# A change to a kernel

A Trainium2 kernel in raw Bass. Each change is traced through the code before it is run; then its result is given, and at the end why.

## The inputs

From the reference program:

~~~python
D_MODEL = 1024
BATCH = 1
SEQ = 512
DEPTH = 1
N_META = 16
BLOCK = 128
WINDOW = 128
HEAD_DIM = 64
A_HEADS = D_MODEL // 256
A_V_DIM = 2 * HEAD_DIM
A_WIDTH = A_HEADS * A_V_DIM
B_HEADS = D_MODEL // 128
B_KV_HEADS = max(1, B_HEADS // 4)
B_GROUP = B_HEADS // B_KV_HEADS
B_WIDTH = B_HEADS * HEAD_DIM
D_FF = -(-8 * D_MODEL // (3 * 256)) * 256
EPS = 1e-6
QA_W = A_HEADS * 2 * HEAD_DIM
KA_W = A_HEADS * 2 * HEAD_DIM
VA_W = A_WIDTH
QB_W = B_WIDTH
KB_W = B_KV_HEADS * HEAD_DIM
VB_W = B_KV_HEADS * HEAD_DIM
GATE_W = D_MODEL
PROJ_W = QA_W + KA_W + VA_W + QB_W + KB_W + VB_W + 2 * GATE_W
DEPTH_2 = 2
N_A_LAYERS = (DEPTH_2 + 1) // 2
N_C_LAYERS = DEPTH_2 // 2
D_FF_2 = 4 * D_MODEL
NEG = -1e30
CONV_WIDTH = D_MODEL // 2
CONV_GROUPS = 8
CONV_K = 3
MLA_HEADS = 8
MLA_NOPE = 64
MLA_ROPE = 32
MLA_V = 64
MLA_KV_RANK = 256
MLA_Q_RANK = 3 * MLA_KV_RANK
ROPE_THETA = 10000.0
MLA_Q_BLOCK = 128
A_IN = 3 * CONV_WIDTH + MLA_Q_RANK + MLA_KV_RANK + MLA_ROPE
NSA_HEADS = 16
def setup_inputs(seed=0):
    out = dict(first_inputs(seed))
    for name, value in second_inputs(seed + 1).items():
        if name != "x":
            out[name + "_2"] = value
    return out
def setup_inputs(seed=0):
    import zlib
    import numpy as np
    out = dict(_drawn_inputs(seed))
    spreads = {}
    factors = {'subln_gain': 3.862,
     'sink_logits': 8.0,
     'a_q_norm_2': 8.0,
     'a_kv_norm_2': 4.289,
     'c_cmp_pe_k_2': 8.0}
    for name, (base, spread) in spreads.items():
        noise = np.random.default_rng([zlib.crc32(name.encode()), seed]).standard_normal(out[name].shape)
        drawn = base * np.exp(spread * noise) if base else spread * noise
        out[name] = __import__('jax').numpy.asarray(drawn.astype(out[name].dtype))
    for name, factor in factors.items():
        out[name] = (out[name] * factor).astype(out[name].dtype)
    return out
~~~

## The kernel

This version passes the check below. Parts that the changes do not touch are left out, as marked.

~~~python
from collections import defaultdict
from contextlib import ExitStack
import numpy as np
import concourse.bass as bass
from concourse import mybir
from concourse.alu_op_type import AluOpType as ALU
ACT = mybir.ActivationFunctionType
AX = mybir.AxisListType
F32 = mybir.dt.float32
F16 = mybir.dt.float16
BF16 = mybir.dt.bfloat16
P = 128
T = 512
NQ = T // P
M = 16
TM = T + M
D = 1024
KD = D // P
HD = 64
# ... lines 20 to 22 left out
KFF2 = FF2 // P
# ... lines 24 to 26 left out
NCMP = 31
NCP = 32
CL = 32
# ... lines 30 to 37 left out
LEADS = ("qa", "ffgu", "cv", "up0", "kvc", "up1")
# ... lines 39 to 44 left out
        self.name, self.kind, self.n, self.k, self.width, self.o0, self.tau0 = name, kind, n, k, width, o0, tau0
# ... lines 46 to 49 left out
class Plan:
    def __init__(self):
        self.st, self.order = {}, []
        self.o = self.tau = self.ms = 0
        self.out_ms, self.unit_ms, self.out_tau, self.marks = [], {}, [], set()
        for name, kind, n, k, width in STAGES:
# ... lines 56 to 70 left out
            else:
                for t in range(n):
                    for kk in range(k):
# ... lines 74 to 79 left out
                        if last:
                            self.out_ms.append(self.ms)
# ... lines 82 to 87 left out
        self.bank, self.before = [], []
# ... lines 89 to 120 left out
    def step(self, tau, width, last):
# ... lines 122 to 124 left out
            self.marks.add((tau, 0))
        if last:
            self.out_ms.append(self.ms)
            self.out_tau.append(tau)
            self.o += 1
        if ends:
            self.unit_ms[tau // TPU] = self.ms
        self.tau += width
STAGES = (
    [("qa", "T", 4, KD, 1), ("qb", "T", 4, KD, 1), ("ka", "T", 4, KD, 1), ("kb", "T", 1, KD, 1),
     ("va", "N", NQ, KD, 4), ("vb", "N", NQ, KD, 1)]
    + [x for n in range(KD) for x in ((f"mrg_ga{n}", "T", 1, KD, 1), (f"mrg_gb{n}", "T", 1, KD, 1),
                                      (f"mrg_a{n}", "T", 1, 4, 1), (f"mrg_b{n}", "T", 1, 4, 1))]
    + [("wo", "T", KD, KD, 1), ("ffgu", "T", 2 * KFF1, KD, 1), ("ffd", "T", KD, KFF1, 1),
       ("cv", "T", 12, KD, 1), ("ckv", "T", 2, KD, 1), ("kr", "T", 1, KD, 1), ("cq", "T", 6, KD, 1),
       ("kn", "T", 4, 2, 1), ("qr", "T", 2, 6, 1), ("qn", "T", 4, 6, 1), ("vm", "N", NQ, 2, 4),
       ("awo", "T", KD, KD, 1), ("up0", "T", KFF2, KD, 1), ("dn0", "T", KD, KFF2, 1),
       ("kvc", "T", 4, KD, 1), ("ks", "T", 2, KD, 1), ("kw", "T", 2, KD, 1), ("ck1", "T", 1, CL, 1), ("cv1", "T", 1, CL, 1),
       ("q2", "T", 8, KD, 1), ("ck2", "T", 1, 1, 1), ("cv2", "T", 1, 1, 1), ("gt", "N", NQ, KD, 1),
       ("vv", "N", NQ, KD, 4),
# ... lines 145 to 151 stand in the diff
SQUARES = [("x0", 8), ("x1", 8), ("x2", 8), ("xb", 8), ("ckv", 2), ("cq", 6), ("ma", 8), ("p1", 8),
           ("mb", 8), ("p2", 8), ("mc", 8), ("p3", 8), ("md", 8)]
NORM = {n: i for i, (n, _) in enumerate(SQUARES)}
DIRECT = ("x2", "ma", "mb", "mc", "md")
LAGGED = ("p1", "p2", "p3")
COPIED = {n: i for i, n in enumerate(n for n, _ in SQUARES if n not in DIRECT)}
PL = Plan()
def square_slots():
    slot, freed, last = [], [], {}
    for name, n in SQUARES:
        for k in range(n):
            x = k % (4 if name in LAGGED else 2)
            freed.append(last.get(x, 0))
            last[x] = len(slot) + 1
            slot.append(x)
    return slot, freed
SQ_SLOT, SQ_FREED = square_slots()
def whole_units(name):
    return -(-PL.st[name].tau0 // TPU) * TPU
CAUSAL_NAT = (((3, 0, 0, 4 * P),), ((2, 0, 0, 3 * P), (0, 3 * P, 0, P)), ((1, 0, 0, 2 * P),))
# ... lines 172 to 178 left out
KINDS = {k.name: k for k in (Kind("diff", 4, 1, 1, FULL, FULL, True, "ya"), Kind("win", 4, 1, 1, BAND, BAND, True, "yb"),
                             Kind("mla", 4, 1, 0, CAUSAL_NAT, CAUSAL_KEYS, False, "ymla"),
# ... lines 181 to 244 left out
        return t if t is not None and t.kind.name in ("diff", "win") else None
# ... lines 246 to 268 left out
                b = (own["nat"] + own["turn"]) % 3
            own[which] += 1
            table[key] = b
            free[which, key] = last.get(b)
            last[b] = done
        for _, _, c in r.pre:
            place(nat, c, ("nat", c + 1), "nat")
        for s in range(-r.ahead, r.n):
            nxt, t = r.at(s + r.ahead), r.turned(s)
            for i in range(r.steps(s)):
                if i == 1 and t is not None:
                    place(turn, t.lse, ("turn", t.lse + 1), "turn")
                if nxt is not None and i < len(nxt.nat):
                    place(nat, nxt.c + i, ("nat", nxt.c + i + 1), "nat")
    return nat, turn, free
RUNS = make_runs()
NAT_BANK, TURN_BANK, RING_FREE = make_rings()
ALL_SLOTS = [s for r in RUNS.values() for s in r.slots]
CHUNKS = {s.c + i: (s, i) for s in ALL_SLOTS for i in range(len(s.nat))}
UNITS = {s.u[i]: (s, i) for s in ALL_SLOTS for i in range(s.n_units)}
# ... lines 289 to 295 stand in the diff
KM0 = 32
KMW = KM0 + P
def nsa_head(j, half):
    return (2 * (j // 4) + half) * 4 + j % 4
def head_rows(half):
    return slice(half * HD, (half + 1) * HD)
def aux_part(half):
    return head_rows(1 - half)
def group_of(j, half):
    return 2 * (j // 4) + half
CONST = {}
def const_columns():
    p = np.arange(P)
    c = np.arange(3 * P)
    parts = []
    def put(name, a):
        a = np.asarray(a, np.float32).reshape(P, -1)
        at = sum(x.shape[1] for x in parts)
        CONST[name] = (at, at + a.shape[1])
        parts.append(a)
# ... lines 316 to 333 left out
    centre = starts + (CL - 1) / 2.0
    t = np.arange(T)
    ok = (starts + CL - 1)[None, :] <= t[:, None]
# ... lines 337 to 401 left out
def build_program(nc, x_in, stream, consts, params, aux, out):
    ctx = ExitStack()
    with ctx:
        def sb(name, shape, dt=F32):
            return ctx.enter_context(nc.sbuf_tensor(name, shape, dt))
        def sem(name):
            return ctx.enter_context(nc.semaphore(name))
# ... lines 409 to 411 left out
        X = sb("X", [P, KD, TM])
# ... lines 413 to 423 left out
        tmp = sb("tmp", [P, 4, T])
        src = sb("src", [P, 2, T])
# ... lines 426 to 455 left out
        def view(at, shape, dt=F32):
            n = int(np.prod(shape))
            cols = n if dt == F32 else (n + 1) // 2
            assert at + cols <= ARENA, (at, shape)
# ... lines 460 to 491 left out
        ffh, at = pair(0, [KFF2, T])
# ... lines 493 to 500 left out
        qr, at = view(at, [3, T])
# ... lines 502 to 514 left out
        kc1, at = view(at, [4, KCW], F16)
        kc2, at = view(at, [4, KCW], F16)
# ... lines 517 to 519 left out
        vcz = acc[:, 0:T].rearrange("p (a b) -> p a b", a=4)
# ... lines 521 to 535 left out
        def extra_values(t):
            if t.kind.name == "diff":
                return vmd[:, t.j, :]
            return vmw if t.kind.name == "win" else vcz[:, 2 * (t.j // 4) + t.j % 2, :]
# ... lines 540 to 548 left out
        def extra_passes(kind, tile):
# ... lines 550 to 554 left out
            return [(q1h[:, tile, :], kc1[:, g, :]), (q2h[:, tile, :], kc2[:, g, :])]
# ... lines 556 to 570 left out
            return lse_cols[:, :, a + n:a + n + 1].rearrange("p q o -> p o q")
        pS = ctx.enter_context(nc.psum_tensor("pS", [P, 4, 512], F32))
        pT = ctx.enter_context(nc.psum_tensor("pT", [P, 2, 512], F32))
        pO = ctx.enter_context(nc.psum_tensor("pO", [P, 2, 512], F32))
        x_loaded = [sem(f"x_loaded{k}") for k in range(KD)]
        par_loaded = sem("par_loaded")
        const_loaded = sem("const_loaded")
        table_loaded = sem("table_loaded")
        raw_loaded = [sem(f"raw_loaded{i}") for i in range(RAW)]
        basics_ready = sem("basics_ready")
        tables_ready = sem("tables_ready")
        hi_split = sem("hi_split")
        lo_split = sem("lo_split")
        mm_done = sem("mm_done")
        evicted = sem("evicted")
        computed = sem("computed")
        rhs_hi = sem("rhs_hi")
        rhs_ready = sem("rhs_ready")
        squared = sem("squared")
        sq_summed = sem("sq_summed")
# ... lines 591 to 596 stand in the diff
        dve_chain = sem("dve_chain")
        tanh_in = sem("tanh_in")
        act_out = sem("act_out")
        sink_in = sem("sink_in")
        sink_exp = sem("sink_exp")
        aux_d_loaded = sem("aux_d_loaded")
        rope_laid = sem("rope_laid")
        rope_last = sem("rope_last")
        zeroed = sem("zeroed")
        meta_summed = sem("meta_summed")
        lse_in = sem("lse_in")
        lse_exp = sem("lse_exp")
        lse_sum = sem("lse_sum")
        y_squared = sem("y_squared")
        y_summed = sem("y_summed")
        y_mean = sem("y_mean")
        y_log = sem("y_log")
        y_rstd = sem("y_rstd")
        y_scaled = sem("y_scaled")
        rope_mm = sem("rope_mm")
# ... lines 617 to 637 left out
        S = PL.st
        def pcol(name, k=0, n=1):
            a = PARAM[name][0]
            return par[:, a + k:a + k + n]
# ... lines 642 to 644 left out
        def z_row(q, j):
            return z[q][:, j + j // 2, :].rearrange("p (r n) -> p r n", r=16)
        def by_place(a):
            return a.rearrange("p (n r) -> p r n", r=16)
# ... lines 649 to 663 left out
        def _(pool):
# ... lines 665 to 671 left out
            filled = [0]
            def fill(a, v):
                pool.memset(a, v).then_inc(zeroed, 1)
                filled[0] += 1
                pool.wait_ge(zeroed, filled[0])
            for a in (lse_cols[:, :, :], km1d, km2d, vmd):
                fill(a, 0.0)
            assert filled[0] == ZERO_DIFF
            pool.wait_ge(tables_ready, 1)
            for a in (km1w, km2w, vmw, vw):
                fill(a, 0.0)
            for half in range(2):
                a = aux_part(half).start
                fill(q2w[aux_part(half), half::2, :], 0.0)
                fill(k2w[aux_part(half), half, :], 8.0)
                fill(km2d[a:a + 32, half::2, KM0:KM0 + M], 8.0)
                fill(km2w[a:a + 32, half, KM0:KM0 + M], 8.0)
            assert filled[0] == ZERO_WIN
            norm_power("x1")
            norm_power("x2")
            norm_power("xb")
            pool.wait_ge(mm_done, PL.out_ms[S["ffd"].o0 + KD - 1])
            pool.wait_ge(rstd_ready, NORM["xb"] + 1)
            for half, a in ((0, 96), (1, 0)):
                fill(qm[a:a + 32, :, half::2, :], 0.0)
                fill(km[a:a + 32, 0, half::2, :], 8.0)
                fill(km[a:a + 32, 1, half::2, :], 0.0)
            assert filled[0] == ZERO_MLA
            norm_power("ckv")
            norm_power("cq")
# ... lines 702 to 707 stand in the diff
            norm_power("md")
        @block.tensor
        def _(pe):
            unit = [-1]
            def weights(tau, n=1):
                u = tau // TPU
                if u != unit[0]:
                    pe.wait_ge(lo_split, u + 1)
                    unit[0] = u
                a = (tau % TPU) * P
                return w_hi[:, u % WR, a:a + n * P], w_lo[:, u % WR, a:a + n * P]
            def bank_free(o):
                if PL.before[o] >= 0:
                    pe.wait_ge(evicted, PL.before[o] + 1)
            def out_T(s, j, rhs, n_cols=T, meta=None, rhs_wait=None, inside=None):
                o = s.o0 + j
                bank_free(o)
                ps = out_bank(o)[:, 0:n_cols]
                for k in range(s.k):
                    if inside is not None and k == s.k - 4:
# ... lines 728 to 742 left out
                    if (tau, 0) in PL.marks:
                        mm.then_inc(mm_done, 1)
            def tile_T(s, j, rhs, k0, k1):
# ... lines 746 to 748 left out
                for k in range(k0, k1):
# ... lines 750 to 754 left out
                    if (tau, 0) in PL.marks:
                        mm.then_inc(mm_done, 1)
# ... lines 757 to 759 left out
            def tile_N(s, lhs, t, k0, k1, meta=None):
# ... lines 761 to 765 left out
                for k in range(k0, k1):
# ... lines 767 to 776 left out
                    if (tau, t) in PL.marks:
                        mm.then_inc(mm_done, 1)
# ... lines 779 to 781 left out
            def lead(s, name, then):
                r = PL.r[name]
                for k in range(s.k):
# ... lines 785 to 794 left out
                    for j in range(LEAD):
# ... lines 796 to 798 left out
                        if (tau, 0) in PL.marks:
                            mm.then_inc(mm_done, 1)
# ... lines 801 to 866 left out
            def nat_scores(t, i):
# ... lines 868 to 870 left out
                if t.kind.name == "mla" and i == 0:
                    pe.wait_ge(rhs_ready, PL.r["qn"] + t.j + 1)
# ... lines 873 to 918 left out
            def unit_values(us):
# ... lines 920 to 931 left out
                for n_, (kb, c0, q0, n) in enumerate(t.keys[i]):
                    for u in us:
                        t = UNITS[u][0]
                        rows = head_rows(t.half) if t.paired else slice(0, P)
# ... lines 936 to 961 left out
            def rest_mla(x):
                if x in (0, 2, 3):
                    tile_T(S["qn"], 3, of(cqs), (0, 0, 2, 4)[x], (2, 2, 4, 6)[x])
# ... lines 965 to 1021 left out
            pe.wait_ge(zeroed, ZERO_WIN)
# ... lines 1023 to 1043 left out
            for j in range(2):
                out_T(S["ckv"], j, xr)
            out_T(S["kr"], 0, xr)
            norm_sum("ckv")
            out_T(S["cq"], 0, xr)
            norm_spread("ckv")
            def rope(n, o):
# ... lines 1051 to 1053 left out
                pe.matmul(rope_bank(n), swap[:, :], qr[:, (2, 0, 1)[n], :], start=True, stop=True).then_inc(rope_mm, 1)
            pe.wait_ge(tables_ready, 1)
            rope(0, S["kr"].o0)
            for j in range(1, 6):
                out_T(S["cq"], j, xr)
            pe.wait_ge(rhs_ready, PL.r["ckv"] + 2)
            for j in range(2):
                out_T(S["kn"], j, of(cks))
            norm_sum("cq")
            for j in range(2, 4):
                out_T(S["kn"], j, of(cks))
            norm_spread("cq")
            out_T(S["qr"], 0, of(cqs), rhs_wait=PL.r["cq"])
            out_T(S["qr"], 1, of(cqs))
            out_T(S["qn"], 0, of(cqs))
            rope(1, S["qr"].o0)
            rope(2, S["qr"].o0 + 1)
            for j in range(1, 3):
                out_T(S["qn"], j, of(cqs))
            pe.wait_ge(zeroed, ZERO_MLA)
            pe.wait_ge(rope_laid, 16 * 8)
            pe.wait_ge(evicted, S["qn"].o0 + 1)
            attention(RUNS["mla"], rest_mla)
            pe.wait_ge(rhs_ready, PL.r["p1"])
# ... lines 1078 to 1080 left out
            def mlp(lay, p_in, h, m):
                lead(S[f"up{lay}"], p_in, f"up{lay}")
                for j in range(LEAD + 2, KFF2):
# ... lines 1084 to 1088 left out
            mlp(0, "p1", "h0", "mb")
            lead(S["kvc"], "p2", "ks")
# ... lines 1091 to 1093 left out
            for c, name in enumerate(("ck1", "cv1")):
# ... lines 1095 to 1097 left out
                for k in range(CL):
# ... lines 1099 to 1102 left out
                    f, l = k == 0, k == CL - 1
# ... lines 1104 to 1106 left out
                    if (tau, 0) in PL.marks:
                        mm.then_inc(mm_done, 1)
# ... lines 1109 to 1121 left out
            mm.then_inc(mm_done, 1)
# ... lines 1123 to 1134 left out
        def _(act):
            n_hi = [0]
            stop = [whole_units("mrg_ga0")]
            def split_hi(tau_last, look=LOOK + 1, most=WR):
                need, most = tau_last // TPU + 1, n_hi[0] + most
                while n_hi[0] < min(max(need, min(need + look, stop[0] // TPU)), max(need, most)):
                    u = n_hi[0]
                    act.wait_ge(raw_loaded[u % RAW], 16 * (u // RAW + 1))
                    if u >= WR:
                        act.wait_ge(mm_done, PL.unit_ms[u - WR])
# ... lines 1145 to 1148 left out
            def hi(r, dst, a, scale=1.0):
                act.activation(dst, a, ACT.Identity, scale=scale).then_inc(rhs_hi, 1)
            def hi_parts(name, dst):
                for n, (a, j) in enumerate(dst):
                    out_of(S[name], n)
                    act.wait_ge(evicted, S[name].o0 + n + 1)
                    hi(PL.r[name] + n, a[0][:, j, :], src[:, n % 2, 0:a[0].shape[2]])
# ... lines 1156 to 1166 left out
            def head_parts(name, j, dst):
                out_of(S[name], j)
                act.wait_ge(evicted, S[name].o0 + j + 1)
                for half in range(2):
                    rows = head_rows(half)
                    ins = act.activation(dst(half)[rows], src[rows, j % 2, :], ACT.Identity)
                ins.then_inc(rhs_hi, 1)
# ... lines 1174 to 1176 left out
            def nat_exp(c):
                t, i = CHUNKS[c]
                act.wait_ge(nat_maxed, c + 1)
                for qi, c0, k0, n in t.nat[i]:
                    a = nat_bank(c)[:, c0:c0 + n]
                    x = 4 * t.b + qi
                    ins = act.activation(a, a, ACT.Exp, bias=stat(st_max, t)[:, x:x + 1], accum_out=stat(st_sum, t)[:, x:x + 1])
                ins.then_inc(nat_exped, 1)
            def key_exp(t, i):
                u = t.u[i]
                if t.kind.name == "nsa" and i == len(t.keys):
                    act.wait_ge(cmp_biased, t.j + 1)
                    a = src[:, t.j % 2, :]
# ... lines 1190 to 1216 left out
            def y_hi(t, dst):
                act.wait_ge(unit_av, t.u_end)
                hi(PL.r[t.kind.rhs] + t.j, dst[0][:, t.j, :], y_bank(t.y))
# ... lines 1220 to 1231 left out
            def y_scaled_hi(t, dst):
                act.wait_ge(y_scaled, t.j + 1)
                hi(PL.r[t.kind.rhs] + t.j, dst[0][:, t.j, :], src[:, t.j % 2, :])
            def attention(run, dst, look_tau, stop_tau):
# ... lines 1236 to 1242 left out
                for s in range(-run.ahead, run.n):
# ... lines 1244 to 1246 left out
                    for i in range(run.steps(s)):
# ... lines 1248 to 1252 left out
                        if nxt is not None and i < len(nxt.nat):
                            pending = nxt.c + i
                            g += 1
                            if run.slots[0].kind.name == "mla" and g == 6:
                                head_parts("qn", 3, lambda half: qm[:, 0, 6 + half, :])
# ... lines 1258 to 1279 left out
            for k in range(KD):
                act.wait_ge(x_loaded[k], 16)
                hi(PL.r["x0"] + k, xa[0][:, k, :], X[:, k, :], pcol("g_mix", k))
# ... lines 1283 to 1303 left out
            for n in range(KD):
# ... lines 1305 to 1312 left out
                hi(PL.r["mrg"] + n, mg[0][:, n, :], src[:, n % 2, :], 0.5 / WS)
            for n in range(KD):
# ... lines 1315 to 1317 left out
                hi(PL.r["x1"] + n, xa[0][:, n, 0:T], X[:, n, 0:T], pcol("g_ffn", n))
            norm_copy("x1")
            for n in range(KFF1):
# ... lines 1321 to 1325 left out
                hi(PL.r["ff"] + n, ffh[0][:, n, :], src[:, n % 2, :])
# ... lines 1327 to 1330 left out
            for n in range(KD):
                act.wait_ge(computed, PL.s["xb"] + n + 1)
                hi(PL.r["xb"] + n, xa[0][:, n, 0:T], X[:, n, 0:T], pcol("g_pre0", n))
                square(PL.q["xb"] + n, X[:, n, 0:T])
            norm_copy("xb")
            for n in range(4):
# ... lines 1337 to 1339 left out
                hi(PL.r["conv"] + n, mx[0][:, n, :], src[:, n % 2, :])
            for name, n_, dst in (("ckv", 2, cks), ("cq", 6, cqs)):
                for n in range(n_):
                    out_of(S[name], n)
                    act.wait_ge(evicted, S[name].o0 + n + 1)
                    square(PL.q[name] + n, src[:, n % 2, :])
                    hi(PL.r[name] + n, dst[0][:, n, :], src[:, n % 2, :], pcol("g_" + name, n))
                    if name == "cq" and n == 0:
                        norm_copy("ckv", to=rsq)
                if name == "ckv":
                    out_of(S["kr"], 0)
            act.wait_ge(rope_done, 1)
            hi(PL.r["kr"], krp[0], qr[:, 2, :])
            for j in range(2):
                head_parts("kn", j, lambda half: km[:, 0, 2 * j + half, :])
            norm_copy("cq")
            for j in range(2, 4):
                head_parts("kn", j, lambda half: km[:, 0, 2 * j + half, :])
            for j in range(2):
                out_of(S["qr"], j)
            out_of(S["qn"], 0)
            for j in range(2):
                act.wait_ge(rope_done, 2 + j)
                hi(PL.r["qr"] + j, qrp[0][:, j, :], qr[:, j, :])
            for j in range(3):
                head_parts("qn", j, lambda half: qm[:, 0, 2 * j + half, :])
            act.preload_act_table_set("natural_log_exp_and_others")
            attention(RUNS["mla"], {"mla": [mx[0][:, 4:8, :], mx[1][:, 4:8, :]]}, S["awo"].tau0, S["cwo"].tau0)
            def post_norm(s, m, g_in=None, p_name=None):
                for n in range(KD - 1):
                    out_of(s, n)
                    act.wait_ge(evicted, s.o0 + n + 1)
                    square(PL.q[m] + n, m_view(m, n))
                o = s.o0 + KD - 1
                out_of(s, KD - 1)
                act.wait_ge(mm_done, PL.out_ms[o])
                square(PL.q[m] + KD - 1, out_bank(o), scale=1.0 / WS)
                if p_name is None:
                    return
                for n in range(KD):
                    act.wait_ge(computed, PL.s[p_name] + n + 1)
                    hi(PL.r[p_name] + n, xa[0][:, n, 0:T], X[:, n, 0:T], pcol(g_in, n))
                    square(PL.q[p_name] + n, X[:, n, 0:T])
            def mlp(lay, p_in, h):
                norm_copy(p_in)
                for n in range(KFF2):
                    out_of(S[f"up{lay}"], n)
                    act.wait_ge(computed, PL.s[h] + n + 1)
# ... lines 1388 to 1400 stand in the diff
                head_parts("kw", j, lambda half: k1h[:, 1, group_of(4 * j, half), :])
            for c, name in enumerate(("ck1", "cv1")):
                out_of(S[name], 0)
                act.wait_ge(tanh_in, 1 + c + 1)
                act.activation(tmp[:, 2, 0:2 * NCMP], tmp[:, 2, 0:2 * NCMP], ACT.Tanh,
                               scale=0.7978845608028654).then_inc(act_out, 1)
                act.wait_ge(computed, PL.s["hid"] + c + 1)
                hi(PL.r["hid"] + c, hid[0][:, c, 0:2 * NCMP], src[:, c, 0:2 * NCMP], 0.5)
            for j in range(8):
                head_parts("q2", j, lambda half: q1h[:, 2 * j + half, :])
            out_of(S["ck2"], 0)
            out_of(S["cv2"], 0)
            for j in range(NQ):
                out_of(S["gt"], j)
            for t in range(NQ):
                out_of(S["vv"], t)
            act.preload_act_table_set("natural_log_exp_and_others")
            act.wait_ge(gate_in, 1)
            act.activation(gate_t[:, 0, :, :], gates, ACT.Exp, scale=-1.0).then_inc(gate_exp, 1)
            act.wait_ge(gate_exp, 1)
# ... lines 1421 to 1426 left out
        def _(dve):
# ... lines 1428 to 1430 left out
            last_lo = [0]
            def formed(s, j):
                split_lo(PL.out_tau[s.o0 + j], look=0)
                dve.wait_ge(mm_done, PL.out_ms[s.o0 + j])
            def link(ins):
                chain[0] += 1
                return ins.then_inc(dve_chain, 1)
            def sync():
                dve.wait_ge(dve_chain, chain[0])
# ... lines 1440 to 1447 left out
            def out_of(s, j=0):
                o = s.o0 + j
                split_lo(PL.out_tau[o], most=splits(s, j))
                dve.wait_ge(mm_done, PL.out_ms[o])
                return out_bank(o)
            def lo(r, dst, a, h, scale=1.0):
                last_lo[0] = r + 1
                dve.wait_ge(rhs_hi, r + 1)
                dve.scalar_tensor_tensor(out=dst, in0=a, scalar=scale, in1=h, op0=ALU.mult,
                                         op1=ALU.subtract).then_inc(rhs_ready, 1)
# ... lines 1458 to 1465 left out
            def norm_rstd(name, n=D, meta=False, to=None):
# ... lines 1467 to 1471 left out
                for t in range(NQ):
                    ins = dve.tensor_scalar(diag[:, t * P:(t + 1) * P], ident[:, :], rt[:, 1, t:t + 1], None, ALU.mult)
                    if t == 1:
                        ins.then_inc(diag_ready, 1)
                if meta:
                    ins = dve.tensor_scalar(diag[0:M, T:TM], ident[0:M, 0:M], rt[0:M, 1, NQ:NQ + 1], None, ALU.mult)
                ins.then_inc(diag_ready, 1)
# ... lines 1479 to 1485 left out
            def direct_norm(name, meanwhile=None):
# ... lines 1487 to 1491 left out
                for t in range(NQ):
                    ins = dve.tensor_scalar(diag[:, t * P:(t + 1) * P], ident[:, :], rt[:, 1, t:t + 1], None, ALU.mult)
                    ins.then_inc(diag_ready if t % 2 else dve_chain if t else sq_summed, 1)
# ... lines 1495 to 1500 left out
            def evict(s, j, dst, r=rs):
                ps = out_of(s, j)
                dve.tensor_tensor(dst, ps, r[:, 0:T], ALU.mult).then_inc(evicted, 1)
# ... lines 1504 to 1510 left out
            def parts_of(name, dst, f=1.0, rcol=None, r=rs):
                s, r0 = S[name], PL.r[name]
                for n in range(len(dst) + 1):
                    if n < len(dst):
# ... lines 1515 to 1517 left out
                        if last_lo[0]:
                            dve.wait_ge(rhs_ready, last_lo[0])
                        to = src[:, n % 2, 0:w]
                        if rcol is not None:
                            ins = dve.tensor_scalar(to, ps[:, 0:w], rcol[:, n:n + 1], None, ALU.mult)
                        elif f != 1.0:
                            ins = dve.scalar_tensor_tensor(out=to, in0=ps, scalar=f, in1=r[:, 0:T], op0=ALU.mult,
                                                           op1=ALU.mult)
                        else:
                            ins = dve.tensor_tensor(to, ps, r[:, 0:T], ALU.mult)
                        ins.then_inc(evicted, 1)
                    if n:
                        a, j = dst[n - 1]
                        w = a[0].shape[2]
                        moved(s, n - 1)
                        lo(r0 + n - 1, a[1][:, j, :], src[:, (n - 1) % 2, 0:w], a[0][:, j, :])
            def moved(s, j):
                dve.wait_ge(evicted, s.o0 + j + 1)
            def row_tables(a, n):
                return a.rearrange("p (t q) -> p t q", q=n)
            def head_lo(r, hi_, lo_, again, j):
                dve.wait_ge(rhs_hi, r + 1)
                last_lo[0] = r + 1
                for half in range(2):
                    rows = head_rows(half)
                    ins = dve.tensor_tensor(lo_(half), src[rows, j % 2, :], hi_(half)[rows], ALU.subtract)
                for half in range(2):
                    if again is not None:
                        ins = dve.tensor_copy(again(half), hi_(half)[head_rows(half)])
                ins.then_inc(rhs_ready, 1)
            def head_parts(name, n, hi_, lo_, again=None, f=1.0, r=rs):
                s, r0 = S[name], PL.r[name]
                for j in range(n + 1):
                    if j < n:
                        ps = out_of(s, j)
                        if last_lo[0]:
                            dve.wait_ge(rhs_ready, last_lo[0])
                        dve.scalar_tensor_tensor(out=src[:, j % 2, :], in0=ps, scalar=f, in1=r[:, 0:T], op0=ALU.mult,
                                                 op1=ALU.mult).then_inc(evicted, 1)
                    if j:
                        moved(s, j - 1)
                        head_lo(r0 + j - 1, lambda half: hi_(j - 1, half), lambda half: lo_(j - 1, half),
                                again and (lambda half: again(j - 1, half)), j - 1)
            def key_parts(name, b):
                head_parts(name, 2, lambda j, half: k1h[:, b, group_of(4 * j, half), :],
                           lambda j, half: k2h[head_rows(half), b, group_of(4 * j, half), :],
                           lambda j, half: k1h[aux_part(half), b, group_of(4 * j, half), :])
            def meta_keys(k1, k2, tile, half, a):
                rows, c = head_rows(half), slice(KM0, KM0 + M)
# ... lines 1567 to 1588 left out
            def extra_sum(kind, qi, n, c):
                dve.wait_ge(nat_exped, c + 1)
                a = tmp[:, n, :]
                if kind == "nsa":
                    m = st_sum[:, :].rearrange("p (h x) -> p h x", x=12)[:, :, 8 + qi]
                    ins = dve.tensor_reduce(m, a.rearrange("p (h n) -> p h n", h=16), AX.X, ALU.add)
                    if qi == NQ - 1:
                        ins.then_inc(cmp_summed, 1)
# ... lines 1597 to 1616 left out
            def nat_max(t, i):
                c = t.c + i
                dve.wait_ge(nat_scored, c + 1)
                for qi, c0, k0, n in t.nat[i]:
                    x = 4 * t.b + qi
                    ins = dve.tensor_reduce(stat(st_max, t)[:, x:x + 1], nat_bank(c)[:, c0:c0 + n], AX.X, ALU.max, negate=True)
                ins.then_inc(nat_maxed, 1)
# ... lines 1624 to 1639 left out
            def cmp_bias(t):
# ... lines 1641 to 1644 left out
                dve.tensor_tensor(src[:, t.j % 2, :], pS[:, u % 3, :], cbias_t[:, t.j // 2, :], ALU.add).then_inc(cmp_biased, 1)
            def split_lse(t):
# ... lines 1647 to 1665 left out
                for n, (x, y) in enumerate(((b, a), (a, c), (c, None))):
                    ins = dve.tensor_copy(lse_pieces(t, n), x)
                    if n == 2:
                        ins.then_inc(lse_split, 1)
                        break
                    link(ins)
# ... lines 1672 to 1678 left out
            def y_lo(t, dst):
                lo(PL.r[t.kind.rhs] + t.j, dst[1][:, t.j, :], y_bank(t.y), dst[0][:, t.j, :])
# ... lines 1681 to 1683 left out
            def y_correct(t):
                dve.wait_ge(y_rstd, t.j + 1)
                v, r0, r1 = sq[:, 0, 0:T], sq[:, 1, 0:T], src[:, t.j % 2, :]
# ... lines 1687 to 1689 left out
            def y_scale(t):
                r0, r1 = sq[:, 1, 0:T], src[:, t.j % 2, :]
# ... lines 1692 to 1696 left out
            def y_scaled_lo(t, dst):
                lo(PL.r[t.kind.rhs] + t.j, dst[1][:, t.j, :], src[:, t.j % 2, :], dst[0][:, t.j, :])
# ... lines 1699 to 1706 left out
            def rest_mla(g):
                if g == 4:
                    dve.wait_ge(rhs_ready, PL.r["qn"] + 2)
                    dve.scalar_tensor_tensor(out=src[:, 1, :], in0=out_of(S["qn"], 3), scalar=MLA_SCALE, in1=rs[:, 0:T], op0=ALU.mult,
                                             op1=ALU.mult).then_inc(evicted, 1)
                if g == 6:
                    moved(S["qn"], 3)
                    head_lo(PL.r["qn"] + 3, lambda half: qm[:, 0, 6 + half, :], lambda half: qm[head_rows(half), 1, 6 + half, :], None, 3)
                if g in (7, 8, 9, 10):
                    value_m(g - 7)
            def value_m(t):
                ps = out_of(S["vm"], t).rearrange("p (j a d) -> p j a d", j=4, a=2)
                for half in range(2):
                    ins = dve.tensor_scalar(vzm[:, t, :, 2 * half * HD:(2 * half + 1) * HD], ps[:, :, half, :], rnk[:, t:t + 1], None,
                                            ALU.mult)
                ins.then_inc(evicted, 1)
            def value_a(t):
                evict_N(S["va"], t, vd[:, 0, t, :], T, rn[:, t:t + 1])
                moved(S["va"], t)
# ... lines 1726 to 1735 left out
            def value_c(t):
                ps = out_of(S["vv"], t).rearrange("p (c d) -> p c d", d=2 * HD)
                for half in range(2):
                    to = vz[:, t, :, :].rearrange("p b (g d) -> p (b g) d", g=2)[:, :, 2 * HD * half:2 * HD * half + HD]
                    ins = dve.tensor_scalar(to, ps[:, :, HD * half:HD * (half + 1)], rn[:, t:t + 1], None, ALU.mult)
                    if half == 0:
                        link(ins)
                ins.then_inc(evicted, 1)
# ... lines 1744 to 1797 left out
            for k in range(KD):
                dve.wait_ge(x_loaded[k], 16)
                lo(PL.r["x0"] + k, xa[1][:, k, :], X[:, k, :], xa[0][:, k, :], pcol("g_mix", k))
# ... lines 1801 to 1816 left out
            dve.tensor_scalar(nsink[:, :], pcol("sink", 0, 8), -1.0, None, ALU.mult).then_inc(tables_ready, 1)
            sync()
            norm("x0", meta=True, to=rn)
            lq = pcol("lam", 0, 256).rearrange("p (a b d) -> p a b d", a=2, b=2)
# ... lines 1821 to 1824 left out
            head_parts("qa", 4, lambda j, half: q1d[:, 2 * j + half, :], lambda j, half: q1d[aux_part(half), 2 * j + half, :],
                       lambda j, half: q2d[head_rows(half), 2 * j + half, :], 0.125)
# ... lines 1827 to 1829 left out
            link(dve.tensor_scalar(lam[:, 3:4], pcol("g_sub"), 1.0 - LINIT, None, ALU.mult))
            sync()
            link(dve.tensor_scalar(nlam[:, :], lam[:, 2:3], -LINIT, None, ALU.add))
            head_parts("qb", 4, lambda j, half: q1w[:, 2 * j + half, :], lambda j, half: q1w[aux_part(half), 2 * j + half, :],
                       lambda j, half: q2w[head_rows(half), 2 * j + half, :], 0.125)
            dve.wait_ge(zeroed, ZERO_DIFF)
            head_parts("ka", 4, lambda j, half: k1d[:, 2 * j + half, :], lambda j, half: k2d[head_rows(half), 2 * j + half, :],
# ... lines 1837 to 1845 left out
            dve.wait_ge(zeroed, ZERO_WIN)
# ... lines 1847 to 1850 left out
            head_parts("kb", 1, lambda j, half: k1w[:, half, :], lambda j, half: k2w[head_rows(half), half, :],
# ... lines 1852 to 1860 left out
            for n in range(KD):
                for c, name in enumerate(("ga", "gb")):
                    evict(S[f"mrg_{name}{n}"], 0, tmp[:, c, :])
# ... lines 1864 to 1869 left out
                moved(s, 0)
                dve.tensor_tensor(src[:, n % 2, :], tmp[:, 2, :], tmp[:, 3, :], ALU.add).then_inc(computed, 1)
                lo(PL.r["mrg"] + n, mg[1][:, n, :], src[:, n % 2, :], mg[0][:, n, :], 0.5 / WS)
# ... lines 1873 to 1876 left out
            for n in range(KD + 1):
                if n < KD:
                    residual(S["wo"], n, 1.0 / WS)
                if n:
                    add_square("x1", n - 1)
                    lo(PL.r["x1"] + n - 1, xa[1][:, n - 1, 0:T], X[:, n - 1, 0:T], xa[0][:, n - 1, 0:T], pcol("g_ffn", n - 1))
            norm("x1")
            s = S["ffgu"]
            for n in range(KFF1):
                evict(s, 2 * n, tmp[:, 0, :])
                evict(s, 2 * n + 1, tmp[:, 2, :])
# ... lines 1888 to 1891 left out
                dve.tensor_tensor(src[:, n % 2, :], tmp[:, 3, :], tmp[:, 2, :], ALU.mult).then_inc(computed, 1)
                lo(PL.r["ff"] + n, ffh[1][:, n, :], src[:, n % 2, :], ffh[0][:, n, :])
# ... lines 1894 to 1900 left out
            for n in range(KD + 1):
                if n < KD:
                    dve.scalar_tensor_tensor(out=X[:, n, 0:T], in0=X[:, n, 0:T], scalar=pcol("g_fin", n),
                                             in1=pT[:, 1, :], op0=ALU.mult, op1=ALU.mult).then_inc(computed, 1)
                if n:
                    lo(PL.r["xb"] + n - 1, xa[1][:, n - 1, 0:T], X[:, n - 1, 0:T], xa[0][:, n - 1, 0:T], pcol("g_pre0", n - 1))
# ... lines 1907 to 1910 left out
            for n in range(4):
                evict(s, 3 * n, tmp[:, 0, :])
                evict(s, 3 * n + 1, tmp[:, 1, :])
                moved(s, 3 * n + 1)
                link(dve.tensor_tensor(vpad[:, 2:2 + T], tmp[:, 0, :], tmp[:, 1, :], ALU.mult))
                sync()
                link(dve.tensor_scalar(tmp[:, 2, :], vpad[:, 2:2 + T], pcol("conv", 3 * n + 2), None, ALU.mult))
                for c in (1, 0):
                    sync()
                    link(dve.scalar_tensor_tensor(out=tmp[:, 2, :], in0=vpad[:, c:c + T], scalar=pcol("conv", 3 * n + c),
                                                  in1=tmp[:, 2, :], op0=ALU.mult, op1=ALU.add))
                evict(s, 3 * n + 2, tmp[:, 0, :])
                sync()
                moved(s, 3 * n + 2)
                dve.tensor_tensor(src[:, n % 2, :], tmp[:, 2, :], tmp[:, 0, :], ALU.mult).then_inc(computed, 1)
                lo(PL.r["conv"] + n, mx[1][:, n, :], src[:, n % 2, :], mx[0][:, n, :])
            def latent(name, n, dst):
                evict(S[name], n, src[:, n % 2, :])
                if name == "cq" and n == 0:
                    dve.wait_ge(norm_mm, NORM["ckv"] + 1)
                add_square(name, n)
                lo(PL.r[name] + n, dst[1][:, n, :], src[:, n % 2, :], dst[0][:, n, :], pcol("g_" + name, n))
            def rope(n):
                if n == 0:
                    dve.wait_ge(table_loaded, 32)
                a = qr[:, (2, 0, 1)[n], :]
# ... lines 1937 to 1941 left out
            for n in range(2):
                latent("ckv", n, cks)
            evict(S["kr"], 0, qr[:, 2, :])
            norm_rstd("ckv", n=256, to=rnk)
            for n in range(6):
                latent("cq", n, cqs)
                if n == 1:
                    rope(0)
            lo(PL.r["kr"], krp[1], qr[:, 2, :], krp[0])
            norm_done("ckv")
            norm_rstd("cq", n=768)
            head_parts("kn", 4, lambda j, half: km[:, 0, 2 * j + half, :], lambda j, half: km[head_rows(half), 1, 2 * j + half, :],
                       None, 1.0, rsq)
            norm_done("cq")
            for j in range(2):
                evict_scaled(S["qr"], j, qr[:, j, :], MLA_SCALE)
            for j in range(2):
                moved(S["qr"], j)
                rope(1 + j)
                lo(PL.r["qr"] + j, qrp[1][:, j, :], qr[:, j, :], qrp[0][:, j, :])
            head_parts("qn", 3, lambda j, half: qm[:, 0, 2 * j + half, :], lambda j, half: qm[head_rows(half), 1, 2 * j + half, :],
                       None, MLA_SCALE)
            attention(RUNS["mla"], {"mla": [mx[0][:, 4:8, :], mx[1][:, 4:8, :]]}, S["awo"].tau0, S["cwo"].tau0, rest_mla)
            def post_norm(s, m, g_post, next_, g_in=None):
# ... lines 1966 to 1978 left out
                for n in range(KD + 1):
                    if n < KD:
                        link(dve.scalar_tensor_tensor(out=tmp[:, n % 2, :], in0=m_view(m, n), scalar=pcol(g_post, n),
                                                      in1=pT[:, 1, :], op0=ALU.mult, op1=ALU.mult))
                    if n and g_in is not None:
                        lo(PL.r[next_] + n - 1, xa[1][:, n - 1, 0:T], X[:, n - 1, 0:T], xa[0][:, n - 1, 0:T], pcol(g_in, n - 1))
                    if n < KD:
                        sync()
                        dve.tensor_tensor(X[:, n, 0:T], X[:, n, 0:T], tmp[:, n % 2, :], ALU.add).then_inc(computed, 1)
                    if g_in is not None and 3 <= n < KD - 1:
                        add_square(next_, n - 3)
                for n in range(KD - 4, KD if g_in is not None else 0):
                    add_square(next_, n)
            def mlp(lay, p_in, h, m):
                norm(p_in)
                s = S[f"up{lay}"]
                for n in range(KFF2 + 1):
                    if n < KFF2:
                        evict(s, n, tmp[:, n % 2, :])
                        moved(s, n)
                        dve.scalar_tensor_tensor(out=src[:, n % 2, :], in0=tmp[:, n % 2, :], scalar=0.0,
                                                 in1=tmp[:, n % 2, :], op0=ALU.max, op1=ALU.mult).then_inc(computed, 1)
                    if n:
# ... lines 2002 to 2023 stand in the diff
            for c, name in enumerate(("ck1", "cv1")):
                ps = out_of(S[name], 0)
                at, b = (0, nc2) if c == 0 else (NCMP, NCMP - 1)
                link(dve.tensor_scalar(cst[:, c:c + 1], ps[:, b:b + 1], 1.0 / WS, None, ALU.mult))
                sync()
                dve.tensor_scalar(tmp[:, 0, 0:nc2], ps[:, at:at + nc2], 1.0 / WS, cst[:, c:c + 1], ALU.mult,
                                  ALU.add).then_inc(evicted, 1)
                moved(S[name], 0)
                zz = tmp[:, 0, 0:nc2]
                t1 = tmp[:, 1, 0:nc2]
                link(dve.tensor_tensor(t1, zz, zz, ALU.mult))
                sync()
                link(dve.tensor_scalar(t1, t1, 0.044715, 1.0, ALU.mult, ALU.add))
                sync()
                dve.tensor_tensor(tmp[:, 2, 0:nc2], t1, zz, ALU.mult).then_inc(tanh_in, 1)
                dve.wait_ge(act_out, 40 + c)
# ... lines 2040 to 2048 stand in the diff
            for g in range(4):
                rows = head_rows(g % 2)
                link(dve.tensor_copy(kc1[rows, g, kcs], tmp[rows, 0, g // 2 * NCMP:(g // 2 + 1) * NCMP]))
            sync()
            for g in range(4):
                rows = head_rows(g % 2)
                link(dve.tensor_copy(kc1[aux_part(g % 2), g, kcs], kc1[rows, g, kcs]))
                ins = dve.tensor_tensor(kc2[rows, g, kcs], tmp[rows, 0, g // 2 * NCMP:(g // 2 + 1) * NCMP], kc1[rows, g, kcs],
                                        ALU.subtract)
                if g < 3:
                    link(ins)
            ins.then_inc(evicted, 1)
            ps = out_of(S["cv2"], 0)
            for gp in range(2):
                for blk in range(4):
                    g = 2 * gp + blk % 2
                    ins = dve.tensor_scalar(vcz[blk * NCP:blk * NCP + NCMP, 2 * gp + blk // 2, blk % 2 * HD:(blk % 2 + 1) * HD],
                                            ps[0:NCMP, g * HD:(g + 1) * HD], 1.0 / WS, None, ALU.mult)
                    if gp == 0 or blk < 3:
                        link(ins)
            ins.then_inc(evicted, 1)
            for t in range(NQ):
                evict_N(S["gt"], t, gates[:, t, :], 48, rn[:, t:t + 1])
            for t in range(NQ):
                moved(S["gt"], t)
# ... lines 2074 to 2082 left out
        def _(sp):
# ... lines 2084 to 2090 left out
            def units(lo, hi):
                rounds = (hi - lo) // RAW
                if rounds > 1:
                    with sp.Fori(0, rounds) as i:
                        for u in range(lo, lo + RAW):
                            sp.wait_ge(lo_split, i * RAW + (u - RAW + 1))
                            sp.dma_start(w_raw[:, u % RAW, :], stream[bass.ds(i * RAW + u, 1), :, :].rearrange("o p w -> (o p) w")).then_inc(raw_loaded[u % RAW], 16)
                    lo += rounds * RAW
                for u in range(lo, hi):
# ... lines 2100 to 2109 left out
            sp.wait_ge(mm_done, PL.out_ms[S["cv"].o0 - 1])
# ... lines 2111 to 2113 left out
            uk = S["kn"].tau0 // TPU + LOOK + RAW - 2
            units(u1, uk)
            sp.wait_ge(rhs_ready, PL.r["kr"] + 1)
# ... lines 2117 to 2119 left out
            ur = min(S["qr"].tau0 // TPU + 1 + LOOK, S["awo"].tau0 // TPU - 1) + RAW
            units(uk, ur)
            for j in range(2):
                sp.wait_ge(rhs_ready, PL.r["qr"] + j + 1)
# ... lines 2124 to 2128 left out
            sp.wait_ge(mm_done, PL.out_ms[S["kvc"].o0 - 1])
# ... lines 2130 to 2136 left out
            for g in range(4):
                rows = aux_part(g % 2)
                sp.dma_start(k2h[rows, :, g, :], aux[:, ka_:ke].rearrange("p (a b) -> p a b", a=2)).then_inc(aux_loaded, 16)
                sp.dma_start(kc2[rows, g, :], aux[:, ca_:ce]).then_inc(aux_loaded, 16)
            u3 = S["ck2"].tau0 // TPU
            units(u2, u3)
            sp.wait_ge(mm_done, PL.out_ms[S["cv1"].o0])
# ... lines 2144 to 2151 left out
def pack_stream(i):
# ... lines 2153 to 2168 left out
    s["cq"], s["ckv"] = a[:, 1536:2304], a[:, 2304:2560]
    s["kr"] = np.tile(a[:, 2560:2592], (1, 4))
    q = i["a_w_q_up_2"][0].reshape(768, 8, 96)
    s["qn"], s["qr"] = q[:, :, :64].reshape(768, 512), q[:, :, 64:].reshape(768, 256)
    kv = i["a_w_kv_up_2"][0].reshape(256, 8, P)
    s["kn"], s["vm"] = kv[:, :, :64].reshape(256, 512), kv[:, :, 64:].reshape(256, 512)
# ... lines 2175 to 2178 left out
    s["kvc"], s["ks"], s["kw"] = np.concatenate([kc, vc], 1), ks, kw
# ... lines 2180 to 2237 left out
~~~

## The check

Each version is built for the chip and then run in the instruction-level simulator with its race detector on. The run must end, and the outputs must be finite and agree with the reference within bounds. A version can fail by a data race, a semaphore race, a deadlock, NaN or inf, wrong values, a read of memory that it has not written, or a refusal by the build. The simulator fills memory that was never written with NaN and refuses most reads of bytes that still belong to an earlier tile.

## Change 1, to the kernel above

~~~diff
--- before.py
+++ after.py
@@ -145,7 +145,7 @@
        ("cwo", "T", KD, KD, 1), ("up1", "T", KFF2, KD, 1), ("dn1", "T", KD, KFF2, 1)]
 )
 RHS = [("x0", 8), ("qa", 4), ("qb", 4), ("ka", 4), ("kb", 1), ("ya", 4), ("yb", 4), ("mrg", 8), ("x1", 8), ("ff", KFF1), ("xb", 8), ("conv", 4),
-       ("ckv", 2), ("cq", 6), ("kr", 1), ("kn", 4), ("qr", 2), ("qn", 4), ("ymla", 4), ("p1", 8), ("h0", KFF2), ("p2", 8), ("z", 4), ("pe", 1),
+       ("ckv", 2), ("cq", 6), ("kr", 1), ("kn", 4), ("qr", 2), ("qn", 4), ("ymla", 4), ("p1", 8), ("h0", KFF2), ("pe", 1), ("p2", 8), ("z", 4),
        ("ks", 2), ("kw", 2), ("hid", 2), ("q2", 8), ("ynsa", 8), ("p3", 8), ("h1", KFF2)]
 SRC = [("mrg", 8), ("ff", KFF1), ("xb", 8), ("conv", 4), ("p1", 8), ("h0", KFF2), ("p2", 8), ("hid", 2),
        ("p3", 8), ("h1", KFF2), ("out", 8)]
@@ -289,7 +289,7 @@
 Y_RHS = {s.y: PL.r[s.kind.rhs] + s.j for s in ALL_SLOTS}
 def slopes(n):
     return (2.0 ** (-8.0 * np.arange(1, n + 1) / n)).astype(np.float32)
-ZERO_DIFF, ZERO_WIN, ZERO_MLA = 4, 16, 22
+ZERO_DIFF, ZERO_WIN, ZERO_MLA, ZERO_CMP = 4, 16, 22, 27
 N_YC = 8
 KC0 = 96
 KCW = KC0 + P
@@ -591,6 +591,7 @@
         norm_mm = sem("norm_mm")
         mean_ready = sem("mean_ready")
         rstd_ready = sem("rstd_ready")
+        bias_laid = sem("bias_laid")
         diag_ready = sem("diag_ready")
         norm_wide = sem("norm_wide")
         rs_ready = sem("rs_ready")
@@ -702,6 +703,11 @@
             norm_power("ma")
             norm_power("p1")
             norm_power("mb")
+            pool.wait_ge(mm_done, PL.out_ms[S["dn0"].o0 + KD - 1])
+            fill(kc1, 0.0)
+            for g in range(4):
+                fill(kc2[head_rows(g % 2), g, :], 0.0)
+            assert filled[0] == ZERO_CMP
             norm_power("p2")
             norm_power("mc")
             norm_power("p3")
@@ -1388,13 +1394,14 @@
                     hi(PL.r[h] + n, ffh[0][:, n, :], src[:, n % 2, :])
             post_norm(S["awo"], "ma", "g_mpre0", "p1")
             mlp(0, "p1", "h0")
+            act.wait_ge(bias_laid, 1)
+            hi(PL.r["pe"], z[0][:, 2, :], src[:, 1, :])
             post_norm(S["dn0"], "mb", "g_pre1", "p2")
             norm_copy("p2")
             for j in range(4):
                 out_of(S["kvc"], j)
                 act.wait_ge(evicted, S["kvc"].o0 + j + 1)
                 hi(PL.r["z"] + j, z_row(0, j), by_place(src[:, j % 2, :]))
-            hi(PL.r["pe"], z[0][:, 2, :], tmp[:, 3, :])
             for j in range(2):
                 head_parts("ks", j, lambda half: k1h[:, 0, group_of(4 * j, half), :])
             for j in range(2):
@@ -2002,22 +2009,27 @@
                         lo(PL.r[h] + n - 1, ffh[1][:, n - 1, :], src[:, (n - 1) % 2, :], ffh[0][:, n - 1, :])
             post_norm(S["awo"], "ma", "g_post0", "p1", "g_mpre0")
             mlp(0, "p1", "h0", "mb")
+            dve.wait_ge(rhs_ready, last_lo[0])
+            link(dve.memset(src[:, 1, :], 0.0))
+            sync()
+            places = src[:, 1, :].rearrange("p (r n) -> p r n", r=16)
+            for c in range(2):
+                ins = dve.tensor_copy(places[:, :, 30 * c:30 * c + 2], pcol("pe", c * CL, CL).rearrange("p (s r) -> p r s", s=2))
+                if c == 0:
+                    link(ins)
+            ins.then_inc(bias_laid, 1)
+            sync()
+            dve.wait_ge(bias_laid, 1)
+            lo(PL.r["pe"], z[1][:, 2, :], src[:, 1, :], z[0][:, 2, :])
             post_norm(S["dn0"], "mb", "g_mpost0", "p2", "g_pre1")
             norm("p2", to=rn)
-            link(dve.memset(tmp[:, 3, :], 0.0))
-            sync()
-            places = tmp[:, 3, :].rearrange("p (r n) -> p r n", r=16)
-            for c in range(2):
-                link(dve.tensor_copy(places[:, :, 30 * c:30 * c + 2], pcol("pe", c * CL, CL).rearrange("p (s r) -> p r s", s=2)))
-            sync()
-            for j in range(4):
-                evict(S["kvc"], j, src[:, j % 2, :])
-                lo(PL.r["z"] + j, z_row(1, j), by_place(src[:, j % 2, :]), z_row(0, j))
-            lo(PL.r["pe"], z[1][:, 2, :], tmp[:, 3, :], z[0][:, 2, :])
-            link(dve.memset(kc1, 0.0))
-            for g in range(4):
-                link(dve.memset(kc2[head_rows(g % 2), g, :], 0.0))
-            link(dve.memset(vcz, 0.0))
+            for j in range(5):
+                if j < 4:
+                    dve.wait_ge(rhs_ready, last_lo[0])
+                    evict(S["kvc"], j, src[:, j % 2, :])
+                if j:
+                    moved(S["kvc"], j - 1)
+                    lo(PL.r["z"] + j - 1, z_row(1, j - 1), by_place(src[:, (j - 1) % 2, :]), z_row(0, j - 1))
             key_parts("ks", 0)
             key_parts("kw", 1)
             nc2 = 2 * NCMP
@@ -2040,9 +2052,11 @@
                 dve.scalar_tensor_tensor(out=src[:, c, 0:nc2], in0=tmp[:, 2, 0:nc2], scalar=1.0, in1=zz, op0=ALU.add,
                                          op1=ALU.mult).then_inc(computed, 1)
                 lo(PL.r["hid"] + c, hid[1][:, c, 0:nc2], src[:, c, 0:nc2], hid[0][:, c, 0:nc2], 0.5)
+            link(dve.memset(vcz, 0.0))
             head_parts("q2", 8, lambda j, half: q1h[:, 2 * j + half, :], lambda j, half: q1h[aux_part(half), 2 * j + half, :],
                        lambda j, half: q2h[head_rows(half), 2 * j + half, :], 0.125)
             ps = out_of(S["ck2"], 0)
+            dve.wait_ge(zeroed, ZERO_CMP)
             link(dve.tensor_scalar(tmp[:, 0, 0:nc2], ps[:, 0:nc2], 1.0 / WS, None, ALU.mult))
             sync()
             kcs = slice(KC0, KC0 + NCMP)
~~~

### Trace

1. The diff, hunk by hunk.
 - `RHS`: "pe" moves from after "z" to before "p2", which shifts the `rhs_hi`/`rhs_ready` numbers of pe, p2 and z.
 - `ZERO_CMP` = 27 and a new semaphore `bias_laid`.
 - Pool: five fills of `kc1` and `kc2[head_rows]` after the last dn0 matmul.
 - ACT: `hi` of pe moves to after `mlp(0)` and reads `src[:, 1, :]` instead of `tmp[:, 3, :]`.
 - DVE: the bias table is built in `src[:, 1, :]` before `post_norm`. The kvc loop is skewed by one. The kc1/kc2 memsets leave DVE.
 - DVE: the `vcz` memset moves to after hid, and a wait on `zeroed` precedes the ck2 eviction.

2. Does each engine still raise the rhs counters in list order? Let h = `PL.r["h0"]`.
 - New starts: pe = h+32, p2 = h+33, z = h+41, ks = h+45. The old ones were p2 = h+32, z = h+40, pe = h+44, ks = h+45. From ks onward nothing moves.
 - ACT order is h0 (32), pe, p2 (8), z (4), ks. DVE order is h0, pe, p2, z, ks.
 - Both match the list, so `lo`'s `dve.wait_ge(rhs_hi, r + 1)` refers to the right activation each time.

3. The bias table in `src[:, 1, :]`. The last mlp trip puts n = 31 in slot 1.
 - ACT's `hi` for h0[31] reads that slot. DVE's `lo` waits on `rhs_hi` h+32 and also reads it.
 - `dve.wait_ge(rhs_ready, last_lo[0])` waits for h+32, so both readers have finished before the memset.
 - The memset is linked and `sync()` precedes the copies, which closes the same-engine write-after-write between them.

4. The copies. `places` is [P,16,32]. c=0 writes columns 0:2 and c=1 writes 30:32.
 - The source is 32 parameter columns viewed as [P,16,2], so the shapes agree.
 - c=0 raises `dve_chain`; c=1 raises `bias_laid` to 1.
 - Could ACT, waiting only on `bias_laid`, miss c=0? The PSUM page calls the VectorE queue strict FIFO and says engine-attached updates fire on completion; c=1 is the later instruction of that queue.
 - DVE itself waits on both: `sync()` and `dve.wait_ge(bias_laid, 1)`. The sole increment of `bias_laid` leaves no ambiguous wait.

5. Can ACT and DVE block each other here? ACT finishes `hi` h0[31], then waits for `bias_laid`.
 - DVE's path to it needs only h0's `lo` results, whose `hi` results are already issued. No `out_of` or `split_lo` sits between.
 - ACT then issues hi pe, and DVE's `lo` pe proceeds. PE may stall meanwhile for split weights, but the bias path does not wait on PE. No cycle.

6. The skewed kvc loop.
 - j=0: wait for `rhs_ready` = h+41 (p2 all done), evict kvc0 into src slot 0.
 - j=1: same wait, evict kvc1 into slot 1. That slot's last users, hi/lo of pe, are covered since h+33 < h+41. Then `moved(kvc0)` and lo z0, which raises h+42.
 - j=2: wait h+42, evict into slot 0. ACT's read for z0 is finished because lo z0 waited for its `rhs_hi`.
 - j=3: wait h+43, slot 1. j=4: `moved(kvc3)`, lo z3, raising h+45.
 - ACT waits `evicted` for each j before its `hi`. `key_parts("ks")` then waits for h+45 before reusing slot 0. The loop closes.

7. The destination `z[.][:, 2, :]`. `z_row` uses rows 0, 1, 3, 4, so row 2 is separate from all four z rows.
 - The writes now come before dn0's matmuls finish, while PE still reads `ffh`, which starts at arena column 0.
 - Does z lie over `ffh`, or over whatever `m_view` names? The placement of z and `m_view` is in left-out lines. No printed line shows an overlap, and none excludes it.

8. Readers of z on PE. The wait in front of the ck1/cv1 matmuls is left out.
 - If it waited for `PL.r["pe"] + 1`, the old value h+45 covered z and the new h+33 would not. If it waits for `PL.r["ks"]`, or for z and pe separately, the value still covers everything.
 - The bank wait `PL.before[o]` for ck1 gives some ordering too, but its table is left out. This stays open.

9. The Pool fills. Counter: 22, then `kc1` gives 23 and four kc2 slices give 27, as asserted and as `ZERO_CMP`.
 - Each fill waits for its own increment. Earlier waits of 4, 16 and 22 are unaffected.
 - The `mm_done` wait is for dn0's last output. sp's kc2 DMAs wait for `PL.out_ms[S["kvc"].o0 - 1]`, which is the same output, so old arena readers are done for both.
 - kc2 fills touch `head_rows(g % 2)` and the DMAs touch `aux_part(g % 2)`: for g=0, partitions 0:64 against 64:128. Disjoint.
 - The operands are SBUF views, legal for GpSimd.
 - `norm_power("mb")` before them and `norm_power("p2")` after keep their order. Mean mb needs dn0 complete anyway, so the added wait cannot form a cycle.

10. Are kc1/kc2 complete before use? `dve.wait_ge(zeroed, ZERO_CMP)` precedes the ck2 tensor_scalar, and the writes to `kc1[rows, g, kcs]` come later in the same queue. The final `evicted` increment of ck2 therefore carries the fills to PE. The fills follow norm mb and come well before ck2 in the flow. Closed, apart from whether `kc1` overlaps the mb buffer, which is not shown.

11. The `vcz` memset. It is linked after hid and before q2. The `sync()` after the ck2 tensor_scalar waits for the whole chain, hence for this memset, and only then come the `vcz` copies for cv2. `vcz` is `acc[:, 0:T]`; no printed line between the old and the new place writes or reads `acc`.

12. The removed `tmp[:, 3, :]` table: its memset, copies, syncs, ACT read and DVE read all go together. The ck1 code uses tmp slots 0, 1 and 2, with its own `evicted`, link and sync waits. Nothing remains that reads slot 3 from the old table.

13. Weighing. Counter order, src reuse, bias ordering, fill count and zero visibility all close. The riskiest new access is the early write of `z[.][:, 2, :]`; its source is closed by `act.wait_ge(bias_laid, 1)`, while its destination depends on unseen placement. The second risk is PE's unseen wait on z. Either would show as a data race. The printed lines point to a pass.

Verdict before the run: it passes the check (chance of passing: 70 in 100).

### Result

The version passed the check. It also gave the right result on a Trainium2 chip.

## Why change 1 passed

A near version failed with a data race:

~~~text
RaceCondition: Single-core race (core 0)
WRITE(src) without proper synchronization with prior op READ(src) which is DVE instruction #1344, but this WRITE is only synchronized with DVE instructions through #1342.
Prior Instruction I-17551 : DVE TensorScalarPtr wait:S[rhs_hi]>=142 out=[dt.float16@arena_set+32256:[[41728, 128], [1, 512]]] in=[dt.float32@src_set+512:[[1024, 128], [1, 512]], 1, dt.float16@arena_set+15872:[[41728, 128], [1, 512]]] op0=AluOpType.mult reverse0=False op1=AluOpType.subtract reverse1=False apply_transpose=False is_tensor_scalar_addr=False is_scalar_tensor_tensor=True is_tensor_tensor_scan=False negate_second_output=False  update:S[rhs_ready]++1
[cut]
~~~

From that version to this one:

~~~diff
--- before.py
+++ after.py
@@ -2010,4 +2010,5 @@
             post_norm(S["awo"], "ma", "g_post0", "p1", "g_mpre0")
             mlp(0, "p1", "h0", "mb")
+            dve.wait_ge(rhs_ready, last_lo[0])
             link(dve.memset(src[:, 1, :], 0.0))
             sync()
@@ -2025,4 +2026,5 @@
             for j in range(5):
                 if j < 4:
+                    dve.wait_ge(rhs_ready, last_lo[0])
                     evict(S["kvc"], j, src[:, j % 2, :])
                 if j:
~~~

The easiest place to break was the reuse of `src[:, 1, :]` right after `mlp(0, "p1", "h0", "mb")`. The last h0 `lo` (n = 31) reads slot 1, and `link(dve.memset(src[:, 1, :], 0.0))` follows on the same engine. `dve.wait_ge(rhs_ready, last_lo[0])` keeps it right. That `lo` raises `rhs_ready` on completion, and it had itself waited for ACT's `rhs_hi`, so both readers are finished.

The near version lacks that wait. Summing `RHS` puts h0 at 110, so h0[31] waits for `rhs_hi` 142, the value in the message. The operands agree: `src_set+512` is slot 1, arena offset 15872 is 31 × 512, and 32256 is 16384 + 15872. Prior instruction I-17551 is therefore the `lo` of h0[31], DVE #1344, while the write was ordered only through #1342. The writer is cut from the message; it is likely the memset.

The deciding rule shows in the message: the checker wants a wait or an explicit drain even between a read and a later write on one DVE queue. The Trainium skill's VectorE page says the DRAIN does not make a same-engine read-after-write safe; it gives no measurement for this write-after-read. The near version on a chip: not run.

The trace in hindsight. The forecast was right. Step 3 decided it, by finding the last h0 `lo` as reader of slot 1 and the wait for h+32, which is 142; step 6 did the same for the kvc loop. Steps 7, 8 and 10 rested on left-out lines: the placement of z and `m_view`, PE's wait before the ck1 and cv1 matmuls, and whether `kc1` overlaps the mb buffer. The pass means that the checker found no race in any of them; it does not reveal those lines. The correct chip result shows no harm seen there, no more.

To carry over. When a scratch slot is given a new writer right after a loop that ends by reading it, find the loop's last reader and check that a wait that covers that reader's completion stands before the write, even when both are DVE instructions, where an explicit drain between them serves too.
